# A change to a kernel

A Trainium2 kernel in raw Bass. Each change is traced through the code before it is run; then its result is given, and at the end why.

## The inputs

From the reference program:

~~~python
D_MODEL = 2048
BATCH = 1
SEQ = 256
DEPTH = 2
MEM_TOKENS = 256
EPS = 1e-6
ROPE_THETA = 10000.0
Q_BLOCK = 128
MLA_HEADS = D_MODEL // 256
QK_NOPE_DIM = 128
QK_ROPE_DIM = 64
QK_HEAD_DIM = QK_NOPE_DIM + QK_ROPE_DIM
V_HEAD_DIM = 128
Q_LORA_RANK = D_MODEL // 4
KV_LORA_RANK = D_MODEL // 8
MLA_WIDTH = MLA_HEADS * V_HEAD_DIM
CONV_WIDTH = D_MODEL // 4
CONV_K = 3
MEM_HEADS = 4
MEM_HEAD_DIM = D_MODEL // 16
MEM_WIDTH = MEM_HEADS * MEM_HEAD_DIM
MIX_WIDTH = MLA_WIDTH + CONV_WIDTH + MEM_WIDTH
IN_SPLITS = (Q_LORA_RANK, KV_LORA_RANK, QK_ROPE_DIM, CONV_WIDTH, CONV_WIDTH, CONV_WIDTH, MEM_WIDTH, MIX_WIDTH)
IN_COLS = Q_LORA_RANK + KV_LORA_RANK + QK_ROPE_DIM + 3 * CONV_WIDTH + MEM_WIDTH + MIX_WIDTH
DEPTH_2 = 1
GRID_W = 64
CTX_LEN = 256
N_MIXERS = 3
N_MOD = 6
MLP_HIDDEN = 4 * D_MODEL
NORM_EPS = 1e-6
FNET_GROUPS = 8
FNET_GROUP_DIM = D_MODEL // FNET_GROUPS
HGRN_EXPAND = 128
HGRN_HEADS = D_MODEL // HGRN_EXPAND
HGRN_DK = HGRN_EXPAND
HGRN_CHUNK = 16
def setup_inputs(seed=0):
    out = dict(first_inputs(seed))
    for name, value in second_inputs(seed + 1).items():
        if name != "x":
            out[name + "_2"] = value
    return out
def setup_inputs(seed=0):
    import zlib
    import numpy as np
    out = dict(_drawn_inputs(seed))
    spreads = {}
    factors = {'q_norm_g': 8.0, 'kv_norm_g': 8.0, 'mem_norm_g': 8.0, 'b_mod_2': 6.4, 'norm_g_2': 4.31}
    for name, (base, spread) in spreads.items():
        noise = np.random.default_rng([zlib.crc32(name.encode()), seed]).standard_normal(out[name].shape)
        drawn = base * np.exp(spread * noise) if base else spread * noise
        out[name] = __import__('jax').numpy.asarray(drawn.astype(out[name].dtype))
    for name, factor in factors.items():
        out[name] = (out[name] * factor).astype(out[name].dtype)
    return out
~~~

## The kernel

This version passes the check below. Parts that the changes do not touch are left out, as marked.

~~~python
from contextlib import ExitStack
import concourse.bass as bass
from concourse import mybir
F32 = mybir.dt.float32
F32R = mybir.dt.float32r
I32 = mybir.dt.int32
BF16 = mybir.dt.bfloat16
ALU = mybir.AluOpType
ACT = mybir.ActivationFunctionType
AX_X = mybir.AxisListType.X
P = 128
D = 2048
SEQ = 256
MT = SEQ // P
KT = D // P
DEPTH = 2
HEADS, NOPE, ROPE, VD = 8, 128, 64, 128
QHEAD = NOPE + ROPE
QL, KVL = 512, 256
QLT, KVT = QL // P, KVL // P
CW = 512
CT = CW // P
MH = 4
EPS = 1e-6
NMOD = 6
MODCOLS = NMOD * D
C_Q = 0
C_KV = C_Q + QL
C_GB = C_KV + KVL + ROPE
C_GC = C_GB + CW
C_XIN = C_GC + CW
C_QM = C_XIN + CW
C_GATE = C_QM + MH * P
UNITW = 2048
RAW = 4
HIR = 4
AHEAD = 3
GROUPS = (
# ... lines 39 to 44 left out
NG = len(GROUPS)
UNIT_AT = [sum(g[3] for g in GROUPS[:i]) for i in range(NG + 1)]
LU = UNIT_AT[-1]
LH = 2 * LU
H_AT = [2 * u for u in UNIT_AT]
G_OF = {name: i for i, name in reversed(list(enumerate(g[0] for g in GROUPS)))}
ENDED = {H_AT[g + 1]: g for g in range(NG)}
MK_END = H_AT[1] - 2
assert LU % RAW == 0 and LH % HIR == 0 and NG % 2 == 1
FN_H = DEPTH * LH
ML_H = FN_H + 32
END_H = ML_H + 4 * 64
def acc_of(g):
    return (g + 1) % 2
def group_of(s):
    return max(g for g in range(NG) if H_AT[g] <= s)
ACT_READS = [g for g in range(NG) if GROUPS[g][1] != "FP"]
DVE_READS = [g for g in range(NG) if GROUPS[g][0] in ("mem", "uq", "wo") or GROUPS[g][1] == "FP"]
PAIRED = [g for g in range(NG) if GROUPS[g][1] == "FP"]
def act_reads(l, g):
    return l * len(ACT_READS) + sum(r <= g for r in ACT_READS)
def dve_reads(l, g):
    return l * len(DVE_READS) + sum(r <= g for r in DVE_READS)
ACT0, DVE0 = act_reads(DEPTH - 1, NG - 1), dve_reads(DEPTH - 1, NG - 1)
DVE1 = DVE0 + 4
BY_TOKEN = (FN_H - 8, ML_H - 8, END_H - 8)
def free_after(step):
    late = any(s + 4 <= step < s + 8 for s in BY_TOKEN)
    return step - (2 if late else 1) * HIR + 1
def stage_end(step):
    return min(s + 8 for s in BY_TOKEN if step < s + 8)
GATE_PART = (2, 0, 1, 3)
QK_AT = [59 + 3 * h for h in range(HEADS)] + [84 + 3 * h for h in range(MH)]
NH = HEADS + MH
PT_LAG, PV_LAG = 4, 6
NORM_LAG, T_LAG, HI_LAG, KPE_LAG = 2, 4, 5, 6
C_CONV = 2 * KT + QLT + KVT
G_CONST = C_CONV + 3 * CT + 10
X_SQ_AT = (6, 2)
X_N_AT = (9, 5)
X_T_AT = (11, 9)
LAT_AT = (H_AT[G_OF["qlat"] + 1], H_AT[G_OF["kvlat"] + 1])
MSQ_AT = (0, 1, 2, 3)
MSUM_AT, MROW_AT = 5, 8
MEM_AT = {f: 4 * (f // 4 - 1) + f % 4 // 2 for f in range(4, KT)}
MEM_HEAD = {f: LH - 10 + 2 * f for f in range(4)}
MOD_PASS = ((0, 4, 0), (2 * D, 2, 64), (3 * D, 4, 96), (5 * D, 2, 160))
MOD_UNITS = 192
MRING = 3
MOD_LEAD = 4
M3_BUSY = {q + PV_LAG for q in QK_AT}
HEAVY = ({21, 24, 26, 28, 30, 31, 32, 33, 39, 40, 41, 42, 44, 46, 48, 49, 51, 52, 54, 55, 56, 63} | set(range(64, 69)) | {72, 77, 84, 91, 98, 119, 126, 133}
         | {e + i for e in (88, 96, 104, 112) for i in range(2)} | {120, 128, 136})
def mod_slots():
    for l in range(DEPTH):
        for s in range(LH):
            if (18 <= s < 139 and s not in HEAVY or l and s in (3, 6, 7)) and l * LH + s < BY_TOKEN[0] - 3:
                yield l * LH + s
    for s in range(1, 22):
        if s % 8:
            yield FN_H + s
    for q in range(2):
        for s in range(64):
            if s % 8 in (2, 3, 5, 6) and (q or s > 8):
                yield ML_H + 64 * q + s
def may_sum(step):
    if step < FN_H:
        s = step % LH
        return 18 <= s < LH - 1 and s not in M3_BUSY and s - 1 not in M3_BUSY and step < BY_TOKEN[0] - 1
    if step < ML_H:
        return step < BY_TOKEN[1] - 1
    return 37 <= (step - ML_H) % 64 <= 44
MOD_LAST = [p[2] for p in MOD_PASS[1:]] + [MOD_UNITS]
def pass_of(j):
    return max(c for c, p in enumerate(MOD_PASS) if p[2] <= j)
def mod_plan():
    units, sums, free = {}, {}, -1
    for step in mod_slots():
        if len(units) == MOD_UNITS or step <= free:
            continue
        units[step] = len(units)
        if len(units) in MOD_LAST:
            free = step + 2
            while not may_sum(free):
                free += 1
            sums[free] = MOD_LAST.index(len(units))
    return units, sums
MOD_AT, MOD_SUM = mod_plan()
assert len(MOD_AT) == MOD_UNITS and len(MOD_SUM) == len(MOD_PASS)
MOD_END = {c: step for step, c in MOD_SUM.items()}
CV_AT = 6
GATE_ROW = (114, 116, 118, 121)
assert MOD_END[1] < LH + GATE_ROW[0] and MOD_END[2] < BY_TOKEN[1]
PI = 3.1415925
INV_TURN = 0.15915494309189535
ROUNDER = 12582912.0
TURN_PARTS = (6.28125, 0.001934051513671875, 1.255422830581665e-06, 2.430840251310684e-10)
def half_of(step):
    if step >= FN_H:
        return 1024
    g = GROUPS[group_of(step % LH)]
    return g[2] * g[4] // 2
def build_program(nc, x, memt, positions, small, w_in, w_uq, w_ukv, w_mk, w_mv, w_o, post_g,
                  consts, rope_c, dft, cvec, bmod, ng2, w_mod, w_fnet, w_mlp_in, w_mlp_out, out):
    scratch = nc.dram_tensor("mod_rows", [2 * KT, P], F32).ap()
    ctx = ExitStack()
    with ctx:
        origin = nc.sbuf_base + (-nc.sbuf_base) % 64
        def at(name, shape, kb, dt=F32):
            return nc.alloc_sbuf_tensor_at(name, shape, dt, offset=origin + int(kb * 1024))
        def sem(name):
            return ctx.enter_context(nc.semaphore(name))
        H = at("H", [P, 2, KT, SEQ], 0, F32R)
        Y = at("Y", [P, 2, KT, SEQ], 32, F32R)
        Hhi, Hlo, Yhi, Ylo = H[:, 0], H[:, 1], Y[:, 0], Y[:, 1]
        raw = [at(f"raw{i}", [P, UNITW], 64 + 8 * i) for i in range(RAW)]
        wlo = [at(f"wlo{i}", [P, UNITW], 64 + 8 * i, F32R) for i in range(RAW)]
        whi = [at(f"whi{i}", [P, UNITW // 2], 96 + 4 * i, F32R) for i in range(HIR)]
        X = at("X", [P, MT, D], 112)
        A = 128
# ... lines 165 to 170 left out
        U = at("U", [P, CT, SEQ + 2], A + 6)
# ... lines 172 to 175 left out
        O = at("O", [P, KT, SEQ], A + 12)
        xn = at("xn", [P, MT, D], A + 12)
        csx = at("csx", [P, MT, 2 * SEQ], A + 36)
        otok = at("otok", [P, MT, D], A + 12)
        qpe = at("qpe", [P, HEADS // 2, SEQ], A + 28)
        kn = at("kn", [P, HEADS, SEQ], A + 32)
        qn = at("qn", [P, MT, QL], A + 32)
        kvn = at("kvn", [P, MT, KVL + 2 * ROPE], A + 36)
        swap = at("swap", [P, SEQ], A + 38)
        qr = at("qr", [P, HEADS, SEQ], 32, F32R)
        krh = at("krh", [P, SEQ], A + 40, F32R)
        krl = at("krl", [P, SEQ], A + 41, F32R)
        kr = at("kr", [P, SEQ], A + 41)
        V = at("V", [P, MT, HEADS * VD], A + 42)
        sqlat = at("sqlat", [P, MT, QL], A + 42, BF16)
        mkT = at("mkT", [P, MH, SEQ], A + 50)
        mv = at("mv", [P, MT, MH * P], A + 54)
        cosT = at("cosT", [P, SEQ], A + 58)
        sinT = at("sinT", [P, SEQ], A + 59)
        mrow = at("mrow", [P, SEQ], A + 60)
        pos = at("pos", [P, SEQ], A + 46, I32)
        ang = at("ang", [P, 2, SEQ], A + 47)
        mrot = at("mrot", [P, MT, P], A + 45)
        memx = at("memx", [P, KT, SEQ], 48)
        msq = at("msq", [P, KT, SEQ], 32)
        memh = at("memh", [P, 8, SEQ], A + 28, F32R)
        meml = at("meml", [P, 8, SEQ], A + 36, F32R)
        post = at("post", [P, D], A + 44)
        AB = at("AB", [P, KT, SEQ], 32)
        pq = at("pq", [P, 2, 2, SEQ], 48)
        mix = at("mix", [P, 2, 2, SEQ], 52)
        rowb = at("rowb", [P, D], A + 52)
        cross = at("cross", [P, CT, SEQ], A + 4)
        xhalf = [at(f"xhalf{i}", [P, 2, SEQ], 60 + 2 * i) for i in range(2)]
        pre = at("pre", [P, CT, SEQ], A + 28)
        sqr = at("sqr", [P, CT, SEQ], A + 32)
        vtmp = at("vtmp", [P, 4, SEQ], A + 36)
        fin = at("fin", [P, MT, D], A + 36)
        modw = [at(f"modw{i}", [P, 1024], A + 61 + 4 * i) for i in range(MRING)]
        modacc = at("modacc", [P, 1024], A + 73)
        cs = at("cs", [P, MT, 2 * SEQ], A + 32)
        early = [at(f"early{i}", [P, 4, 1024], kb, F32R) for i, kb in enumerate((0, 32, 0))]
        m = A + 77
        ident = at("ident", [P, P], m)
        ones = at("ones", [P, 8], m + 0.5)
        sel = at("sel", [P, 8], m + 0.53125)
        gs = at("gs", [P, G_CONST], m + 0.5625)
        alike = at("alike", [P, 6 * P], 32)
        modT = at("modT", [P, NMOD * KT], m + 0.8125)
        ngs = at("ngs", [P, 4 * KT], m + 1.1875)
        R = at("R", [P, 2 * KT], m + 1.4375)
        A1 = at("A1", [P, KT], m + 1.5625)
        S1 = at("S1", [P, KT], m + 1.625)
        A2 = at("A2", [P, KT], m + 1.6875)
        cv = at("cv", [P, 3 * KT], m + 1.75)
        ropev = at("ropev", [P, 2], m + 1.9375)
        sc = at("sc", [P, 96], m + 1.96875)
        SS, MS, RS = 0, 4, 8
        LS, LM, LR = 12, 16, 20
        NM, RSUM, RINV = 24, 28, 32
        OM, OR = 46, 48
        POW, EPSC, MX = 50, 52, 54
        PS, PN, XP, XN = 64, 5, 80, 3
        cvx = at("cvx", [P, 96], m + 2.34375)
        assert origin + (m + 2.71875) * 1024 <= nc.sbuf_top
        banks = ctx.enter_context(nc.psum_tensor("banks", [P, 8, 512], F32))
        flat_banks = banks.rearrange("p b n -> p (b n)")
        acc = [flat_banks[:, 1024 * i:1024 * (i + 1)] for i in range(2)]
        M = [banks[:, 4 + i, :] for i in range(4)]
        pair = [flat_banks[:, 1024 * i:1024 * (i + 1)] for i in range(4)]
        MODCOL = 480
        def bank(g):
            return banks[:, g, :]
        raw_in = [sem(f"raw_in{i}") for i in range(RAW)]
        first_in = sem("first_in")
        hi_ready, lo_ready, half_used = sem("hi_ready"), sem("lo_ready"), sem("half_used")
        acc_act, acc_dve = sem("acc_act"), sem("acc_dve")
        ident_in, x_in, small_in, post_in = map(sem, ("ident_in", "x_in", "small_in", "post_in"))
        mem_in = [sem(f"mem_in{i}") for i in range(4)]
        memr_in = [sem(f"memr_in{i}") for i in range(2)]
        vec_in, rope_in, c_in, dft_in = map(sem, ("vec_in", "rope_in", "c_in", "dft_in"))
        ones_set, pow_set = sem("ones_set"), sem("pow_set")
        rope_step, ang_ready, sin_ready, c_exp, cv_step = map(sem, ("rope_step", "ang_ready", "sin_ready", "c_exp", "cv_step"))
        sq_step, pool_step = sem("sq_step"), sem("pool_step")
        mem_sq, mem_add, mem_sum, mem_ss, mem_rstd, mem_rot, mem_T, mem_row, mem_hi, mem_lo = map(sem, (
            "mem_sq", "mem_add", "mem_sum", "mem_ss", "mem_rstd", "mem_rot", "mem_T", "mem_row", "mem_hi", "mem_lo"))
        x_ss, x_rstd, x_xn, x_T, x_hi, x_lo = map(sem, ("x_ss", "x_rstd", "x_xn", "x_T", "x_hi", "x_lo"))
        LN = ("ss", "rstd", "norm", "T", "hi", "lo")
        lat = [{n: sem(f"{w}_{n}") for n in LN} for w in ("q", "kv")]
        rope_hi, rope_lo = sem("rope_hi"), sem("rope_lo")
        kpe_T, swap_in, rope_prod, rope_out, conv_step = map(sem, ("kpe_T", "swap_in", "rope_prod", "rope_out", "conv_step"))
        S_ready, mx_ready, nm_ready, exp_ready, inv_ready, P_ready, PT_done, PT_out, PV_done, o_out = map(sem, (
            "S_ready", "mx_ready", "nm_ready", "exp_ready", "inv_ready", "P_ready", "PT_done", "PT_out", "PV_done", "o_out"))
        g_tanh, y_val, y_hi, y_lo = map(sem, ("g_tanh", "y_val", "y_hi", "y_lo"))
        row_sq, o_ms, o_rstd, x_new, x_ms = map(sem, ("row_sq", "o_ms", "o_rstd", "x_new", "x_ms"))
        mod_in = [sem(f"mod_in{i}") for i in range(MRING)]
        mod_used, mod_T, mod_out = map(sem, ("mod_used", "mod_T", "mod_out"))
        r_ready, r_T, rows_ready, rows_out = map(sem, ("r_ready", "r_T", "rows_ready", "rows_out"))
        row_in = [sem(f"row_in{i}") for i in range(2)]
        token_done, row_out, x_part = map(sem, ("token_done", "row_out", "x_part"))
        csx_ready, ab_ps, ab_out, ab_val, f_ps, f_pq, f_mix, f_hi, f_lo = map(sem, (
            "csx_ready", "ab_ps", "ab_out", "ab_val", "f_ps", "f_pq", "f_mix", "f_hi", "f_lo"))
        x2_xn, x2_T, x2_val, x2_hi, x2_lo = map(sem, ("x2_xn", "x2_T", "x2_val", "x2_hi", "x2_lo"))
        x_copied, x_sum, conv_in, conv_out = map(sem, ("x_copied", "x_sum", "conv_in", "conv_out"))
        sel_set, cv_T, cv_ready = sem("sel_set"), sem("cv_T"), sem("cv_ready")
        first_hi, first_lo, mem_first = sem("first_hi"), sem("first_lo"), sem("mem_first")
        m_cross, m_pre, m_sq, m_hi, m_lo = map(sem, ("m_cross", "m_pre", "m_sq", "m_hi", "m_lo"))
        fin_step, stored = sem("fin_step"), sem("stored")
        def flat(ap):
            return ap.rearrange("p h n -> p (h n)")
        def load_unit(sp, u, dst, src):
            if u >= RAW:
                sp.wait_ge(half_used, 2 * (u - RAW) + 2)
            sp.dma_start(dst, src).then_inc(raw_in[u % RAW], 16)
        def loaded(step):
            u = step // 2
            return (first_in, 16) if step == 0 else (raw_in[u % RAW], 16 * (u // RAW + 1))
        def weight_rows(w, k0, nk, c0, n):
            return w[k0 * P:(k0 + nk) * P, c0:c0 + n].rearrange("(k p) n -> p k n", p=P)
        def slot(u, nk, n):
            return raw[u % RAW][:, 0:nk * n].rearrange("p (k n) -> p k n", k=nk)
        def hi_part(step, n):
            for i, s in enumerate(BY_TOKEN):
                if s <= step < s + 4:
                    return early[i][:, step - s, 0:n]
            return whi[step % HIR][:, 0:n]
        def split_hi(act, step):
            u, n = step // 2, half_of(step)
            arrived, n_in = loaded(step)
            act.wait_ge(arrived, n_in)
            if step >= HIR:
                act.wait_ge(half_used, free_after(step))
            nc.scalar.activation(hi_part(step, n), raw[u % RAW][:, (step % 2) * n:(step % 2) * n + n],
                                 ACT.Copy).then_inc(hi_ready, 1)
        def split_lo(dve, step):
            u, n = step // 2, half_of(step)
            dve.wait_ge(hi_ready, step + 1)
            part = slice((step % 2) * n, (step % 2) * n + n)
            nc.vector.tensor_tensor(wlo[u % RAW][:, part], raw[u % RAW][:, part],
                                    hi_part(step, n).bitcast(F32), ALU.subtract).then_inc(lo_ready, 1)
        def mm(o, a, b, start, stop):
            return nc.tensor.matmul(o, a, b, start=start, stop=stop, skip_group_check=True)
        def halves(step, width, nk):
            n = nk * width
            hi = hi_part(step, n).rearrange("p (k n) -> p k n", n=width)
            lo = wlo[step // 2 % RAW][:, (step % 2) * n:(step % 2) * n + n].rearrange("p (k n) -> p k n", n=width)
            return hi, lo
        def fm_half(step, ps, act_in, cols, k0, nk, first, last, width, only=None):
            hi, lo = halves(step, width, nk)
            ah, al = act_in
            for kk in only or range(nk):
                k = k0 + kk
                for t, col in enumerate(cols):
                    o = ps[:, t * SEQ:(t + 1) * SEQ]
                    mm(o, col(hi[:, kk, :]), ah[:, k, :], first and kk == 0 and t % 2 == 0, False)
                    mm(o, col(hi[:, kk, :]), al[:, k, :], False, False)
                    w = mm(o, col(lo[:, kk, :]), ah[:, k, :], False, last and kk == nk - 1)
            return w
        def tm_half(step, ps, act_in, k0, nk, first, last, width, tokens=range(MT)):
            hi, lo = halves(step, width, nk)
            ah, al = act_in
            for kk in range(nk):
                k = k0 + kk
                for t in tokens:
                    o = ps[:, t * 512:t * 512 + width]
                    tok = slice(t * P, (t + 1) * P)
                    mm(o, ah[:, k, tok], hi[:, kk, :], first and kk == 0, False)
                    mm(o, ah[:, k, tok], lo[:, kk, :], False, False)
                    w = mm(o, al[:, k, tok], hi[:, kk, :], False, last and kk == nk - 1)
            return w
        def paired(l, g):
            return l * len(PAIRED) + PAIRED.index(g) + 1
        def fp_half(step, ps, k0, nk, first, last):
            hi, lo = halves(step, 256, nk)
            for kk in range(nk):
                k = k0 + kk
                for t in range(2):
                    cols = slice(t * P, (t + 1) * P)
                    mm(ps[:, 512 * t:512 * t + 512], hi[:, kk, cols], H[:, :, k, :], first and kk == 0, False)
                    w = mm(ps[:, 512 * t:512 * t + SEQ], lo[:, kk, cols], Hhi[:, k, :], False, last and kk == nk - 1)
            return w
        def pair_half(step, b0, k0, nk, first, last):
            hi, lo = halves(step, 512, nk)
            for kk in range(nk):
                k = k0 + kk
                for t in range(4):
                    cols = slice(t * P, (t + 1) * P)
                    mm(banks[:, b0 + t, :], hi[:, kk, cols], H[:, :, k, :], first and kk == 0, False)
                    w = mm(banks[:, b0 + t, 0:SEQ], lo[:, kk, cols], Hhi[:, k, :], False, last and kk == nk - 1)
            return w
        def ukv_half(step, ps, k, first, last):
            hi, lo = halves(step, 512, 1)
            fm_half(step, ps, (kvh, kvl), [lambda w: w[:, 0:NOPE], lambda w: w[:, 256:256 + NOPE]], k, 1, first, last, 512)
            def vcols(w):
                return w[:, 0, :].rearrange("p (h c) -> p h c", h=2)[:, :, NOPE:NOPE + VD]
            for t in range(MT):
                o = ps[:, 512 + t * SEQ:512 + (t + 1) * SEQ].rearrange("p (h c) -> p h c", h=2)
                tok = slice(t * P, (t + 1) * P)
                mm(o, kvh[:, k, tok], vcols(hi), first and t == 0, False)
                mm(o, kvh[:, k, tok], vcols(lo), False, False)
                w = mm(o, kvl[:, k, tok], vcols(hi), False, last)
            return w
        def latent_tile(w, k):
            return M[2 * w + k // 2][:, k % 2 * SEQ:(k % 2 + 1) * SEQ]
        def x2_place(f):
            return bank(4 + f // 2 % 4)[:, f % 2 * SEQ:(f % 2 + 1) * SEQ]
        four = [lambda w, t=t: w[:, t * P:(t + 1) * P] for t in range(4)]
        def mem_tile(l, f):
            return memx[:, f, :] if l == 0 else memr[:, f // 4 % 2, f % 4, :]
        def mod(i):
            return modT[:, i * KT:(i + 1) * KT]
        def ng(i):
            return ngs[:, i * KT:(i + 1) * KT]
        block = ctx.enter_context(nc.Block())
        @block.sync
        def _(sp):
            mem_w = (w_mk, w_mv)
            def load_mods(step):
                for s in (step, step + 1):
                    if s in MOD_AT:
                        j = MOD_AT[s]
                        if j >= MRING:
                            sp.wait_ge(mod_used, j - MRING + 1)
                        col, groups, j0 = MOD_PASS[pass_of(j)]
                        n, k = P // groups, (j - j0) * (P // groups)
                        sp.dma_start(modw[j % MRING][:, :], w_mod[k:k + n, col:col + 1024 * groups].rearrange(
                            "n (e c) -> n e c", e=groups)).then_inc(mod_in[j % MRING], 16)
            def load_mem(b):
                sp.dma_start(memr[:, b % 2, :, :], memt[4 * b:4 * b + 4].rearrange("k p n -> p k n")).then_inc(memr_in[b % 2], 16)
            def load_memx(b):
                sp.dma_start(memx[:, 4 * b:4 * b + 4, :], memt[4 * b:4 * b + 4].rearrange("k p n -> p k n")).then_inc(mem_in[b], 16)
            for i in range(2):
                sp.dma_start(memx[:, 2 * i:2 * i + 2, :], memt[2 * i:2 * i + 2].rearrange("k p n -> p k n")).then_inc((mem_first, mem_in[0])[i], 16)
                sp.dma_start(raw[0][:, 1024 * i:1024 * (i + 1)].rearrange("p (k n) -> p k n", k=2),
                             weight_rows(w_mk[0], 2 * i, 2, 0, 512)).then_inc((first_in, raw_in[0])[i], 16)
            for l in range(DEPTH):
                src = {"qlat": (w_in[l], C_Q), "kvlat": (w_in[l], C_KV), "gc": (w_in[l], C_GC), "uq": (w_uq[l], 0),
                       "ukv": (w_ukv[l], 0), "xin": (w_in[l], C_XIN), "gb": (w_in[l], C_GB), "qmem": (w_in[l], C_QM),
                       "gate": (w_in[l], C_GATE), "wo": (w_o[l], 0)}
                for g, (name, kind, width, units, nk) in enumerate(GROUPS):
                    for i in range(units):
                        at_unit = UNIT_AT[g] + i
                        u = l * LU + at_unit
                        if kind == "MEM":
                            if u:
                                load_unit(sp, u, slot(u, nk, width), weight_rows(mem_w[i % 2][l], i // 2 * nk, nk, 0, width))
                            if l == 0 and 1 <= i < 4:
                                load_memx(i)
                            if l == 0 and i == 3:
                                sp.dma_start(ident[:, :], consts).then_inc(ident_in, 16)
                                sp.dma_start(cv[:, 0:KT], cvec).then_inc(c_in, 16)
                                sp.dma_start(ropev[:, :], rope_c).then_inc(rope_in, 16)
                                sp.dma_start(pos[:, :], positions.partition_broadcast(P)).then_inc(rope_in, 16)
                                sp.dma_start(modT[:, :], bmod).then_inc(vec_in, 16)
                                sp.dma_start(ngs[:, :], ng2).then_inc(vec_in, 16)
                            if l == 0 and i == 4:
                                sp.dma_start(X[:, :, :], x.rearrange("(t p) d -> p t d", p=P)).then_inc(x_in, 16)
                            if l and at_unit in (2, 4):
                                b = at_unit // 2 + 1
                                sp.wait_ge(mem_lo, l * KT + 4 * (b - 1))
                                load_mem(b)
                        else:
                            w, c0 = src[name]
                            if name == "gate":
                                of = g - G_OF[name]
                                c0 = C_GATE + (2 * GATE_PART[of // 2] + of % 2 - of) * width
                            load_unit(sp, u, slot(u, nk, width),
                                      weight_rows(w, i * nk, nk, c0 + (g - G_OF[name]) * width, width))
                        load_mods(2 * u - MOD_LEAD)
                    if g == G_OF["wo"] - 1:
                        sp.wait_ge(o_out, l * NH + NH)
                        sp.wait_ge(conv_step, 12 * l + 12)
                        if l + 1 < DEPTH:
                            sp.dma_start(gs[:, :], small[l + 1]).then_inc(small_in, 16)
                        else:
                            sp.dma_start(cs[:, :, :], dft.rearrange("(t p) n -> p t n", p=P)).then_inc(dft_in, 16)
                        sp.dma_start(post[:, :], post_g[l:l + 1, :].partition_broadcast(P)).then_inc(post_in, 16)
                    if g == G_OF["wo"] + 1 and l + 1 < DEPTH:
                        sp.wait_ge(y_lo, l * 4 + 4)
                        load_mem(0)
                        load_mem(1)
            for i in range(4):
                u = FN_H // 2 + i
                load_unit(sp, u, slot(u, 4, 512), weight_rows(w_fnet, 4 * i, 4, 0, 512))
                load_mods(2 * u - MOD_LEAD)
            for n in range(1, 4):
                for i in range(4):
                    u = FN_H // 2 + 4 * n + i
                    load_unit(sp, u, slot(u, 4, 512), weight_rows(w_fnet, 4 * i, 4, 512 * n, 512))
                    load_mods(2 * u - MOD_LEAD)
            for q in range(4):
                for n in range(8):
                    for i in range(4):
                        u = ML_H // 2 + 32 * q + 4 * n + i
                        w = w_mlp_in[:, D * q:D * (q + 1)] if n < 4 else w_mlp_out[D * q:D * (q + 1), :]
                        load_unit(sp, u, slot(u, 4, 512), weight_rows(w, 4 * i, 4, 512 * (n % 4), 512))
                        load_mods(2 * u - MOD_LEAD)
            for i in range(2 * MT):
                sp.wait_ge(x_new, 10 + i + 1)
                t, c = i // 2, slice(i % 2 * (D // 2), (i % 2 + 1) * (D // 2))
                sp.dma_start(out[t * P:(t + 1) * P, c], X[:, t, c]).then_inc(stored, 16)
            sp.wait_ge(stored, 32 * MT)
        @block.gpsimd
        def _(pool):
            nc.gpsimd.memset(ones[:, :], 1.0).then_inc(ones_set, 1)
            nc.gpsimd.memset(sc[:, POW:POW + 2], -0.5).then_inc(pow_set, 1)
            nc.gpsimd.memset(sc[:, EPSC:EPSC + 2], EPS).then_inc(pow_set, 1)
            nc.gpsimd.memset(sc[:, PS:PS + 16], EPS).then_inc(pow_set, 1)
            nc.gpsimd.memset(sc[:, XP:XP + 8], EPS).then_inc(pow_set, 1)
            pool.wait_ge(pow_set, 4)
            n_rstd = iter(range(1, 99))
            def power(m0, r0, done, n=1):
                nc.gpsimd.tensor_tensor(sc[:, r0:r0 + n], sc[:, m0:m0 + n], sc[:, POW:POW + n], ALU.pow).then_inc(done, 1)
            def rstd(s0, m0, r0, done):
                nc.gpsimd.tensor_tensor(sc[:, m0:m0 + 2], sc[:, s0:s0 + 2], sc[:, EPSC:EPSC + 2], ALU.add).then_inc(pool_step, 1)
                pool.wait_ge(pool_step, next(n_rstd))
                power(m0, r0, done, 2)
            for l in range(DEPTH):
                if l:
                    pool.wait_ge(o_ms, l)
                    power(OM, OR, o_rstd, 2)
                if l == 0:
                    pool.wait_ge(mem_ss, 1)
                    rstd(SS, MS, RS, mem_rstd)
                pool.wait_ge(x_ss, l + 1)
                rstd(SS + 2, MS + 2, RS + 2, x_rstd)
                for i in range(2):
                    pool.wait_ge(lat[i]["ss"], l + 1)
                    rstd(LS + 2 * i, LM + 2 * i, LR + 2 * i, lat[i]["rstd"])
            for stage in range(3):
                for t in range(MT):
                    pool.wait_ge(o_ms, DEPTH - 1 + 2 * stage + t + 1)
                    power(OM + t, OR + t, o_rstd)
                    if stage < 2:
                        pool.wait_ge(x_ms, 2 * stage + t + 1)
                        power(MS + 2 + t, RS + 2 + t, x_rstd)
        @block.scalar
        def _(act):
            def square(t, n):
                nc.scalar.activation(junk[:, :], X[:, t, :], ACT.Square, scale=D ** -0.5,
                                     accum_out=sc[:, SS + 2 + t:SS + 3 + t]).then_inc(sq_step, 1)
                act.wait_ge(sq_step, n)
            def row_square(tile, n, t):
                q = junk[:, t * 512 + 1024 * (n % 2):(t + 1) * 512 + 1024 * (n % 2)]
                nc.scalar.activation(q, tile, ACT.Square, scale=D ** -0.5,
                                     accum_out=sc[:, PS + PN * t + n:PS + PN * t + n + 1]).then_inc(row_sq, 1)
            def row_squares(tiles, n):
                for t in range(MT):
                    row_square(tiles[t], n, t)
            def x_squares(stage, t):
                for c in range(2):
                    act.wait_ge(x_new, 2 + 4 * stage + 2 * t + c + 1)
                    nc.scalar.activation(junk[:, 1024 * c:1024 * (c + 1)], X[:, t, 1024 * c:1024 * (c + 1)], ACT.Square, scale=D ** -0.5,
                                         accum_out=sc[:, XP + XN * t + c:XP + XN * t + c + 1]).then_inc(x_part, 1)
                act.wait_ge(x_part, 4 * stage + 2 * t + 2)
            def token_end(stage, t):
                if t == 0:
                    act.wait_ge(token_done, stage + 1)
                else:
                    act.wait_ge(half_used, BY_TOKEN[stage] + 8)
            def round_mem(l, f):
                if l == 0:
                    act.wait_ge(mem_first if f < 2 else mem_in[f // 4], 16)
                else:
                    act.wait_ge(memr_in[f // 4 % 2], 16 * (f // 8 + 1))
                if f >= 8:
                    act.wait_ge(half_used, l * LH + 4 * (f // 4 - 2) + 3 + f % 4 // 2)
                nc.scalar.activation(memh[:, f % 8, :], mem_tile(l, f), ACT.Copy,
                                     scale=gs[:, KT + f:KT + f + 1]).then_inc(mem_hi, 1)
            act.dma_start(gs[:, :], small[0]).then_inc(small_in, 16)
            act.wait_ge(ones_set, 1)
            act.wait_ge(pow_set, 4)
            nc.scalar.activation(junk[:, 0:8], ones[:, :], ACT.Copy)
            act.wait_ge(small_in, 16)
            round_mem(0, 0)
            act.wait_ge(first_in, 16)
            nc.scalar.activation(whi[0][:, 0:512], raw[0][:, 0:512], ACT.Copy).then_inc(first_hi, 1)
            round_mem(0, 1)
            nc.scalar.activation(whi[0][:, 512:1024], raw[0][:, 512:1024], ACT.Copy).then_inc(hi_ready, 1)
            for f in range(2, 4):
                round_mem(0, f)
            split_hi(act, 1)
            split_hi(act, 2)
            def write_row(i):
                act.wait_ge(rows_ready, i + 1)
                act.dma_start(scratch[i * KT:(i + 1) * KT, :], rows[i][:, :]).then_inc(rows_out, 16)
            def spread_row(i):
                part = scratch[i * KT:(i + 1) * KT, :]
                act.wait_ge(rows_out, 16 * i + 16)
                act.dma_start(rowb[:, :], part.rearrange("k p -> (k p)").partition_broadcast(P)).then_inc(row_in[i], 16)
            def rotary_hi(l, i):
                act.wait_ge(rope_out, l * 5 + i + 1)
                if i == 0:
                    nc.scalar.activation(krh[:, :], kr[:, :], ACT.Copy).then_inc(rope_hi, 1)
                else:
                    nc.scalar.activation(qr[0:64, 2 * i - 2, :], qpe[0:64, i - 1, :], ACT.Copy)
                    nc.scalar.activation(qr[64:128, 2 * i - 1, :], qpe[64:128, i - 1, :], ACT.Copy).then_inc(rope_hi, 1)
            def ended(act, l, g):
                name = GROUPS[g][0]
                a = acc[acc_of(g)]
                i = g - G_OF[name]
                act.wait_ge(half_used, l * LH + H_AT[g + 1])
                if name == "mem":
                    for t in range(MT):
                        w = nc.scalar.activation(mv[:, t, :], a[:, t * 512:(t + 1) * 512], ACT.Copy, scale=sc[:, RS + t:RS + t + 1])
                    w.then_inc(acc_act, 1)
                if name in ("qlat", "kvlat"):
                    w, n = (0, QL) if name == "qlat" else (1, KVL)
                    for t in range(MT):
                        i = nc.scalar.activation(sqlat[:, t, 0:n], a[:, t * 512:t * 512 + n], ACT.Square, scale=n ** -0.5,
                                                 accum_out=sc[:, LS + 2 * w + t:LS + 2 * w + t + 1])
                    i.then_inc(lat[w]["ss"], 1)
                if g in PAIRED:
                    if name == "gate" and i >= 2:
                        act.wait_ge(x_sum, 8 * l + i - 1)
                    if name == "qmem":
                        act.wait_ge(conv_out, 2 * l + i + 1)
                    nc.scalar.activation(xhalf[acc_of(g)][:, :, :], a.rearrange("p (t e n) -> p t e n", t=2, e=2)[:, :, 1, :],
                                         ACT.Copy).then_inc(x_copied, 1)
                if name == "uq":
                    rotary_hi(l, i)
                    for b in range(4):
                        w = nc.scalar.activation(swap[32 * b:32 * b + 32, :], a[32 * (b ^ 1):32 * (b ^ 1) + 32, 512:768], ACT.Copy)
                    w.then_inc(swap_in, 1)
                    nc.scalar.activation(flat(O[:, 2 * i:2 * i + 2, :]), a[:, 0:512], ACT.Copy).then_inc(acc_act, 1)
                if name == "ukv":
                    if i == 0:
                        rotary_hi(l, 4)
                    nc.scalar.activation(V[:, :, 256 * i:256 * i + 256],
                                         a[:, 512:1024].rearrange("p (t n) -> p t n", t=MT), ACT.Copy)
                    if i == 3:
                        act.wait_ge(rope_out, l * 5 + 5)
                    nc.scalar.activation(flat(kn[:, 2 * i:2 * i + 2, :]), a[:, 0:512], ACT.Copy).then_inc(acc_act, 1)
                if name == "wo":
                    row_squares([a[:, t * 512:(t + 1) * 512] for t in range(MT)], i)
                    act.wait_ge(row_sq, 2 * (4 * l + i) + 2)
                    act.sem_inc(acc_act, 1)
            def latent_normed(l, w):
                act.wait_ge(lat[w]["rstd"], l + 1)
                a = acc[acc_of(G_OF["qlat"] + w)]
                o, n = ((qn, QL), (kvn, KVL))[w]
                for t in range(MT):
                    i = nc.scalar.activation(o[:, t, 0:n], a[:, t * 512:t * 512 + n], ACT.Copy, scale=sc[:, LR + 2 * w + t:LR + 2 * w + t + 1])
                if w:
                    for t in range(MT):
                        i = nc.scalar.activation(kvn[:, t, n:].rearrange("p (e c) -> p e c", e=2),
                                                 a[:, t * 512 + n:t * 512 + n + ROPE].unsqueeze(1).broadcast_to([P, 2, ROPE]), ACT.Copy)
# ... lines 623 to 625 left out
            def latent_hi(l, w, nt):
                hi = (qlh, kvh)[w]
                for k in range(nt):
                    if k % 2 == 0:
                        act.wait_ge(lat[w]["T"], l * nt // 2 + k // 2 + 1)
                    r = (QLT if w else 0) + k
                    nc.scalar.activation(hi[:, k, :], latent_tile(w, k), ACT.Copy, scale=gs[:, 2 * KT + r:2 * KT + r + 1]).then_inc(lat[w]["hi"], 1)
# ... lines 633 to 754 left out
            for s in range(32):
                if FN_H + s + AHEAD < ML_H:
                    split_hi(act, FN_H + s + AHEAD)
                if s and s % 8 == 0:
                    n = s // 8 - 1
                    act.wait_ge(half_used, FN_H + s)
                    row_squares([acc[n % 2][:, t * 512:(t + 1) * 512] for t in range(MT)], n)
                    act.wait_ge(row_sq, 2 * (4 * DEPTH + n) + 2)
# ... lines 763 to 772 left out
            def x2_value(p):
                act.wait_ge(x2_T, p + 1)
                if p >= 2:
                    act.wait_ge(x2_lo, p - 1)
                for f in (2 * p, 2 * p + 1):
                    nc.scalar.activation(vtmp[:, f % 4, :], x2_place(f), ACT.Identity, scale=A2[:, f:f + 1],
                                         bias=modT[:, 3 * KT + f:3 * KT + f + 1]).then_inc(x2_val, 1)
            def x2_round(p):
                act.wait_ge(x2_val, 2 * p + 2)
                nc.scalar.activation(Hhi[:, 2 * p:2 * p + 2, :], vtmp[:, 2 * p % 4:2 * p % 4 + 2, :], ACT.Copy).then_inc(x2_hi, 1)
# ... lines 783 to 787 left out
            def whole_squares(j):
                act.wait_ge(acc_dve, DVE1 + 12 + j + 1)
                row_squares([otok[:, t, j * 512:(j + 1) * 512] for t in range(MT)], j)
            for q in range(4):
                base = ML_H + 64 * q
                for s in range(64):
# ... lines 794 to 800 left out
                    if s in (8, 16, 24, 32):
                        j = s // 8 - 1
                        act.wait_ge(half_used, base + s)
                        nc.scalar.activation(cross[:, :, :], banks[:, 4 * (j % 2):4 * (j % 2) + 4, SEQ:], ACT.Copy).then_inc(m_cross, 1)
                        act.wait_ge(m_sq, 4 * q + j + 1)
# ... lines 806 to 818 left out
        def _(dve):
            def tt(o, a, b, op):
                return nc.vector.tensor_tensor(o, a, b, op)
            def step(ins, n):
                ins.then_inc(rope_step, 1)
                dve.wait_ge(rope_step, n)
            n_rope = 5 + len(TURN_PARTS)
            def angles():
                dve.wait_ge(rope_in, 32)
                step(nc.vector.tensor_copy(ang[:, 1, :], pos[:, :]), 1)
                step(nc.vector.tensor_scalar(sinT[:, :], ang[:, 1, :], ropev[:, 0:1], None, ALU.mult), 2)
                step(nc.vector.tensor_scalar(cosT[:, :], sinT[:, :], INV_TURN, ROUNDER, ALU.mult, ALU.add), 3)
                step(nc.vector.tensor_scalar(cosT[:, :], cosT[:, :], ROUNDER, None, ALU.subtract), 4)
                for i, part in enumerate(TURN_PARTS):
                    step(nc.vector.scalar_tensor_tensor(sinT[:, :], cosT[:, :], -part, sinT[:, :], ALU.mult, ALU.add), 5 + i)
                step(nc.vector.tensor_scalar(ang[:, 0, :], sinT[:, :], -PI, PI, ALU.max, ALU.min), n_rope)
                nc.vector.tensor_scalar(ang[:, 1, :], ang[:, 0, :], 0.5, None, ALU.mult).then_inc(ang_ready, 1)
            def mem_rest(l, f):
                dve.wait_ge(mem_hi, l * KT + f + 1)
                nc.vector.scalar_tensor_tensor(meml[:, f % 8, :], mem_tile(l, f), gs[:, KT + f:KT + f + 1],
                                               memh[:, f % 8, :].bitcast(F32), ALU.mult, ALU.subtract).then_inc(mem_lo, 1)
            def residual(n):
                for t in range(MT):
                    nc.vector.scalar_tensor_tensor(X[:, t, :], otok[:, t, :], sc[:, OR + t:OR + t + 1], X[:, t, :],
                                                   ALU.mult, ALU.add).then_inc(x_new, 1)
                dve.wait_ge(x_new, 2 * n + 2)
            def token_residual(stage, t, a, gain):
                dve.wait_ge(row_sq, 2 * (4 * (DEPTH + stage) - 1) + t + 1)
                nc.vector.tensor_reduce(sc[:, OM + t:OM + t + 1], sc[:, PS + PN * t:PS + PN * t + PN], AX_X, ALU.add).then_inc(o_ms, 1)
                tt(otok[:, t, 1536:], a[:, t * 512:(t + 1) * 512], gain[:, 1536:], ALU.mult).then_inc(row_out, 1)
                dve.wait_ge(row_out, 2 * stage + t + 1)
                dve.wait_ge(o_rstd, DEPTH - 1 + 2 * stage + t + 1)
                for c in (slice(0, D // 2), slice(D // 2, D)):
                    nc.vector.scalar_tensor_tensor(X[:, t, c], otok[:, t, c], sc[:, OR + t:OR + t + 1], X[:, t, c],
                                                   ALU.mult, ALU.add).then_inc(x_new, 1)
            def token_norm(stage, t):
                dve.wait_ge(x_part, 4 * stage + 2 * t + 2)
                nc.vector.tensor_reduce(sc[:, MS + 2 + t:MS + 3 + t], sc[:, XP + XN * t:XP + XN * t + XN], AX_X, ALU.add).then_inc(x_ms, 1)
                dve.wait_ge(x_rstd, DEPTH + 2 * stage + t + 1)
            def scaled_rows(a, gain, n, squared):
                for t in range(MT):
                    dve.wait_ge(row_sq, squared + t + 1)
                    w = tt(otok[:, t, n * 512:(n + 1) * 512], a[:, t * 512:(t + 1) * 512], gain[:, n * 512:(n + 1) * 512], ALU.mult)
                return w
            def row_sums():
                return nc.vector.tensor_reduce(sc[:, OM:OM + 2], sc[:, PS:PS + MT * PN].rearrange("p (t n) -> p t n", t=MT), AX_X, ALU.add)
# ... lines 865 to 881 left out
            def mod_added(at_step):
                if at_step - 1 in MOD_SUM:
                    c = MOD_SUM[at_step - 1]
                    col, groups, _ = MOD_PASS[c]
                    dve.wait_ge(mod_T, c + 1)
                    cols = modT[:, col // P:col // P + 8 * groups].rearrange("p (e t) -> p e t", e=groups)
                    tt(cols, M[3][:, MODCOL:MODCOL + 8 * groups].rearrange("p (t e) -> p e t", e=groups), cols, ALU.add).then_inc(mod_out, 1)
            def mod_step(at_step):
                if at_step in MOD_AT:
                    mod_unit(at_step)
# ... lines 892 to 901 left out
            def wo_ended(l, i):
                dve.wait_ge(post_in, 16 * l + 16)
                scaled_rows(acc[acc_of(G_OF["wo"] + i)], post, i, 2 * (4 * l + i)).then_inc(acc_dve, 1)
# ... lines 905 to 925 left out
            def halves_of(g):
                return acc[acc_of(g)].rearrange("p (t e n) -> p t e n", t=2, e=2)[:, :, 0, :]
            def rotary_lo(l, i):
                dve.wait_ge(rope_hi, l * 5 + i + 1)
                if i == 0:
                    w = tt(krl[:, :], kr[:, :], krh[:, :].bitcast(F32), ALU.subtract)
                else:
                    tt(qr[64:128, 2 * i - 2, :], qpe[0:64, i - 1, :], qr[0:64, 2 * i - 2, :].bitcast(F32), ALU.subtract)
                    w = tt(qr[0:64, 2 * i - 1, :], qpe[64:128, i - 1, :], qr[64:128, 2 * i - 1, :].bitcast(F32), ALU.subtract)
                w.then_inc(rope_lo, 1)
            def ended(l, g):
# ... lines 937 to 941 left out
                if g in DVE_READS and name != "mem":
                    dve.wait_ge(half_used, l * LH + H_AT[g + 1])
                if name == "uq":
                    rotary_lo(l, i)
# ... lines 946 to 980 left out
            def latent_rest(l, w, nt):
                lo, hi = ((qll, qlh), (kvl, kvh))[w]
                for k in range(nt):
                    if k % 2 == 0:
                        dve.wait_ge(lat[w]["hi"], l * nt + k + 2)
                    r = (QLT if w else 0) + k
                    i = nc.vector.scalar_tensor_tensor(lo[:, k, :], latent_tile(w, k), gs[:, 2 * KT + r:2 * KT + r + 1],
                                                       hi[:, k, :].bitcast(F32), ALU.mult, ALU.subtract)
                i.then_inc(lat[w]["lo"], 1)
            def rotary_keys(l):
                dve.wait_ge(swap_in, 5 * l + 1)
                tt(kr[:, :], M[0][:, 0:SEQ], cosT[:, :], ALU.mult)
                tt(swap[:, :], swap[:, :], sinT[:, :], ALU.mult).then_inc(rope_prod, 1)
                dve.wait_ge(rope_prod, 5 * l + 1)
                tt(kr[:, :], kr[:, :], swap[:, :], ALU.add).then_inc(rope_out, 1)
                dve.wait_ge(rope_out, 5 * l + 1)
            for l in range(DEPTH):
                base = l * LH
                for s in range(LH):
# ... lines 1000 to 1069 left out
                    if s == MK_END:
                        dve.wait_ge(half_used, base + s)
                        dve.wait_ge(mem_row, 1)
                        tt(mkT[:, :, :], acc[0].rearrange("p (t n) -> p t n", n=SEQ),
# ... lines 1074 to 1160 left out
            def x2_rest(p):
                dve.wait_ge(x2_hi, p + 1)
                tt(Hlo[:, 2 * p:2 * p + 2, :], vtmp[:, 2 * p % 4:2 * p % 4 + 2, :], Hhi[:, 2 * p:2 * p + 2, :].bitcast(F32),
                   ALU.subtract).then_inc(x2_lo, 1)
# ... lines 1165 to 1168 left out
            def final_gain(j):
                if j == 0:
                    dve.wait_ge(row_in[1], 16)
                dve.wait_ge(acc_dve, DVE1 + 12 + j + 1)
                for t in range(MT):
                    c = slice(j * 512, (j + 1) * 512)
                    w = tt(fin[:, t, c], otok[:, t, c], rowb[:, c], ALU.mult)
                w.then_inc(fin_step, 1)
            for q in range(4):
                base = ML_H + 64 * q
                for s in range(65 if q < 3 else 64):
# ... lines 1180 to 1203 left out
                    if s in (40, 48, 56, 64):
                        j = s // 8 - 5
                        dve.wait_ge(half_used, base + s)
                        part = otok[:, :, j * 512:(j + 1) * 512]
                        mine = pair[j].rearrange("p (t n) -> p t n", t=MT)
# ... lines 1209 to 1216 left out
            for t in range(MT):
                if t == 0:
                    dve.wait_ge(token_done, 3)
                else:
                    dve.wait_ge(half_used, END_H)
                tt(otok[:, t, c], pair[3][:, t * 512:(t + 1) * 512], otok[:, t, c], ALU.add).then_inc(row_out, 1)
                dve.wait_ge(row_out, 4 + t + 1)
# ... lines 1224 to 1232 left out
        def _(pe):
            pe.wait_ge(ones_set, 1)
            def sums_read(at_step):
                n = sum(t < at_step for t in MOD_SUM)
                if n:
                    pe.wait_ge(mod_out, n)
            def mod_sums(at_step):
                c = MOD_SUM[at_step]
                groups = MOD_PASS[c][1]
                pe.wait_ge(mod_used, MOD_LAST[c])
                pe.wait_ge(sel_set, 1)
                own = sel[:, 0:4] if groups == 4 else sel[:, 4:6]
                for t in range(8):
                    i = mm(M[3][:, MODCOL + groups * t:MODCOL + groups * (t + 1)], modacc[:, t * P:(t + 1) * P], own, True, True)
                i.then_inc(mod_T, 1)
            for l in range(DEPTH):
                base = l * LH
                for s in range(LH if l + 1 < DEPTH else LH - 8):
# ... lines 1251 to 1358 left out
                    if name == "mem":
# ... lines 1360 to 1364 left out
                        if step == 0:
# ... lines 1366 to 1369 left out
                            pe.wait_ge(lo_ready, 1)
                            fm_half(step, acc[0], (memh, meml), four, 0, n, False, False, width, [1]).then_inc(half_used, 1)
                            continue
                        pe.wait_ge(mem_lo, l * KT + k0 + n)
# ... lines 1374 to 1376 left out
                        else:
                            w = fm_half(step, acc[0], (memh, meml), four, k0 % 8, n, k0 == 0, k0 + n == KT, width)
                        w.then_inc(half_used, 1)
                        continue
                    if first and g == 1:
# ... lines 1382 to 1404 left out
                    else:
                        w = ukv_half(step, a, k0, first, last)
                    w.then_inc(half_used, 1)
            def by_token(stage, ps, act_in):
                for t in range(MT):
                    for i in range(8):
# ... lines 1411 to 1416 left out
                        if t:
                            w.then_inc(half_used, 1)
                        elif i == 7:
                            w.then_inc(token_done, 1)
# ... lines 1421 to 1448 left out
            for s in range(24):
# ... lines 1450 to 1461 left out
                pe.wait_ge(lo_ready, step + 1)
                tm_half(step, acc[n % 2], (Hhi, Hlo), 2 * (s % 8), 2, s % 8 == 0, s % 8 == 7, 512).then_inc(half_used, 1)
            def x2_tile(f, t):
                return nc.tensor.transpose(x2_place(f)[:, t * P:(t + 1) * P], xn[:, t, f * P:(f + 1) * P], ident[:, :])
# ... lines 1466 to 1476 left out
            for q in range(4):
                for s in range(64 if q < 3 else 56):
# ... lines 1479 to 1509 left out
                    else:
                        w = tm_half(step, pair[n - 4], (Yhi, Ylo), k0, 2, k0 == 0, k0 == 14, 512)
                    w.then_inc(half_used, 1)
                    if q == 0 and s < 4:
                        pe.wait_ge(x2_xn, 2 * MT)
# ... lines 1515 to 1521 left out
def kernel(**inputs):
# ... lines 1523 to 1526 left out
    def fm(v):
        return np.ascontiguousarray(np.moveaxis(v.reshape(*v.shape[:-1], -1, P), -1, -2))
    pad = np.zeros((DEPTH, P, G_CONST - C_CONV - 3 * CT), np.float32)
    conv = np.moveaxis(a["conv_w"].reshape(DEPTH, 3, CT, P), (1, 2, 3), (3, 2, 1)).reshape(DEPTH, P, 3 * CT)
# ... lines 1531 to 1534 left out
    sign = np.tile(np.repeat(np.array([-1.0, 1.0], np.float32), half), 2)
    rope_c = np.stack([np.tile(freq, P // half), sign], axis=1).astype(np.float32)
# ... lines 1537 to 1541 left out
    arrays = {
        "x": a["x"][0], "memt": a["mem"][0].T.reshape(KT, P, SEQ),
        "positions": a["positions"].reshape(SEQ), "small": np.ascontiguousarray(small),
        "w_in": a["w_in"], "w_uq": uq, "w_ukv": a["w_ukv"], "w_mk": a["w_mk"], "w_mv": a["w_mv"], "w_o": a["w_o"],
        "post_g": a["post_norm_g"], "consts": np.eye(P, dtype=np.float32), "rope_c": rope_c, "dft": dft,
        "cvec": fm(a["c_2"][0]), "bmod": fm(a["b_mod_2"][0]),
# ... lines 1548 to 1552 left out
    aps = {k: nc.dram_tensor(f"in_{k}", v.shape, mybir.dt.from_np(v.dtype), kind="ExternalInput").ap() for k, v in arrays.items()}
    out = nc.dram_tensor("out_0", [SEQ, D], F32, kind="ExternalOutput").ap()
# ... lines 1555 to 1558 left out
~~~

## The check

Each version is built for the chip and then run in the instruction-level simulator with its race detector on. The run must end, and the outputs must be finite and agree with the reference within bounds. A version can fail by a data race, a semaphore race, a deadlock, NaN or inf, wrong values, a read of memory that it has not written, or a refusal by the build. The simulator fills memory that was never written with NaN and refuses most reads of bytes that still belong to an earlier tile.

## Change 1, to the kernel above

~~~diff
--- before.py
+++ after.py
@@ -246,8 +246,7 @@
         MODCOL = 480
         def bank(g):
             return banks[:, g, :]
-        raw_in = [sem(f"raw_in{i}") for i in range(RAW)]
-        first_in = sem("first_in")
+        raw_in = [[sem(f"raw_in{i}_{j}") for j in range(2)] for i in range(RAW)]
         hi_ready, lo_ready, half_used = sem("hi_ready"), sem("lo_ready"), sem("half_used")
         acc_act, acc_dve = sem("acc_act"), sem("acc_dve")
         ident_in, x_in, small_in, post_in = map(sem, ("ident_in", "x_in", "small_in", "post_in"))
@@ -284,12 +283,14 @@
         def flat(ap):
             return ap.rearrange("p h n -> p (h n)")
         def load_unit(sp, u, dst, src):
-            if u >= RAW:
-                sp.wait_ge(half_used, 2 * (u - RAW) + 2)
-            sp.dma_start(dst, src).then_inc(raw_in[u % RAW], 16)
+            n = dst.shape[1] // 2
+            for j in range(2):
+                if u >= RAW:
+                    sp.wait_ge(half_used, 2 * (u - RAW) + j + 1)
+                sp.dma_start(dst[:, j * n:(j + 1) * n, :], src[:, j * n:(j + 1) * n, :]).then_inc(raw_in[u % RAW][j], 16)
         def loaded(step):
             u = step // 2
-            return (first_in, 16) if step == 0 else (raw_in[u % RAW], 16 * (u // RAW + 1))
+            return raw_in[u % RAW][step % 2], 16 * (u // RAW + 1)
         def weight_rows(w, k0, nk, c0, n):
             return w[k0 * P:(k0 + nk) * P, c0:c0 + n].rearrange("(k p) n -> p k n", p=P)
         def slot(u, nk, n):
@@ -407,7 +408,7 @@
             for i in range(2):
                 sp.dma_start(memx[:, 2 * i:2 * i + 2, :], memt[2 * i:2 * i + 2].rearrange("k p n -> p k n")).then_inc((mem_first, mem_in[0])[i], 16)
                 sp.dma_start(raw[0][:, 1024 * i:1024 * (i + 1)].rearrange("p (k n) -> p k n", k=2),
-                             weight_rows(w_mk[0], 2 * i, 2, 0, 512)).then_inc((first_in, raw_in[0])[i], 16)
+                             weight_rows(w_mk[0], 2 * i, 2, 0, 512)).then_inc(raw_in[0][i], 16)
             for l in range(DEPTH):
                 src = {"qlat": (w_in[l], C_Q), "kvlat": (w_in[l], C_KV), "gc": (w_in[l], C_GC), "uq": (w_uq[l], 0),
                        "ukv": (w_ukv[l], 0), "xin": (w_in[l], C_XIN), "gb": (w_in[l], C_GB), "qmem": (w_in[l], C_QM),
@@ -548,7 +549,7 @@
             nc.scalar.activation(junk[:, 0:8], ones[:, :], ACT.Copy)
             act.wait_ge(small_in, 16)
             round_mem(0, 0)
-            act.wait_ge(first_in, 16)
+            act.wait_ge(raw_in[0][0], 16)
             nc.scalar.activation(whi[0][:, 0:512], raw[0][:, 0:512], ACT.Copy).then_inc(first_hi, 1)
             round_mem(0, 1)
             nc.scalar.activation(whi[0][:, 512:1024], raw[0][:, 512:1024], ACT.Copy).then_inc(hi_ready, 1)
~~~

### Trace

1. The diff, in order.
 - Hunk 1: `raw_in` goes from four semaphores to a 4 x 2 nest, one per slot and half; `first_in` is removed.
 - Hunk 2: `load_unit` issues two DMAs per unit, one per half of axis 1 of `dst`, each behind its own `half_used` wait and incrementing `raw_in[u % RAW][j]`. `loaded` returns the semaphore of the step's half.
 - Hunk 3: the two start DMAs into `raw[0]` increment `raw_in[0][0]` and `raw_in[0][1]`.
 - Hunk 4: ScalarE's first wait on a weight load moves from `first_in` to `raw_in[0][0]`, value 16.
 No buffer, bank or SBUF size changes.

2. Semaphore budget. Five semaphores become eight. Counting the printed names: 8 for raw, 3 for hi/lo/half_used, 2 acc, 4 for ident/x/small/post, 6 mem/memr, 4 vec group, 2 set, 5 rope/cv, 2 step, 10 mem_*, 6 x_*, 12 lat, 2 rope hi/lo, 5 kpe group, 10 attention, 4 y, 5 row, 3 mod_in, 3 mod, 4 rows, 2 row_in, 3 token, 9 fourier, 5 x2, 4 x_copied group, 3 sel group, 3 first group, 5 m_*, 2 final. That gives 136. Three more fit in the 256 on the core that the Trainium skill's overview states, of which some are reserved.

3. Does the cut at `n = dst.shape[1] // 2` fall where the readers cut? The readers take `raw[u % RAW][:, (step % 2) * n:...]` with n from `half_of`, which is `g[2] * g[4] // 2`, or width times nk over two. `slot` is `[P, nk, width]`, contiguous, so `dst[:, 0:nk//2, :]` covers columns 0 to nk*width/2 when nk is even. In the late stages `slot(u, 4, 512)` gives n = 2, halves 0:1024 and 1024:2048, and `half_of` gives 1024. The two agree there.

4. Could some group have odd nk, so that `// 2` drops a k-tile? The GROUPS table is left out. The reader closes it: `halves` does `rearrange("p (k n) -> p k n", n=width)` on each half with whole k-tiles, and `ukv_half` calls `halves(step, 512, 1)`, so a ukv unit holds two tiles, half 0 being `dst[:, 0:1, :]` and half 1 `dst[:, 1:2, :]`. A half that is a whole number of tiles makes nk even. The source is sliced on the same axis with the same bounds, from `weight_rows` of shape `[P, nk, n]`, so rows and destination stay matched.

5. Reuse of a half. `raw` and `wlo` share addresses, so the DMA of unit u half j overwrites what ScalarE reads, VectorE rewrites in place and TensorE reads for step 2(u-4)+j. The new wait is `half_used >= 2 * (u - RAW) + j + 1`.
 - u = 4, j = 0: waits for 1, after step 0. Half 1 waits for 2, after step 1.
 - u = 50: 93 and 94, after steps 92 and 93, the halves of unit 46.
 - Last MLP unit, u = END_H/2 - 1: the waits are END_H-9 and END_H-8, after steps END_H-10 and END_H-9, both before the last by-token block.
 The wait admits a write to half j only, and step 2(u-4)+j reads only columns `(step % 2) * n` onward.

6. Does `half_used` = s+1 mean that step s has finished reading its low part? Previously a slot was released only on an even count, so an odd count is now load-bearing. In each printed branch the increment rides on `w`, the last matmul of the step, and the skill says that matmuls start and complete in program order. The branches whose lines are left out are not visible. But `free_after(step)` already returns step-3 in the ordinary case, releasing `whi[step % HIR]` after step-4 with odd counts too, and the high and low parts of a step are read by the same interleaved loop. `fp_half`, `pair_half`, `fm_half`, `tm_half` and `ukv_half` all show that mix. Releasing the low part at the same count therefore has the same basis in what the matmuls read.

7. The early step 0. It issues matmuls on both k-tiles, ending with `fm_half(..., [1]).then_inc(half_used, 1)`, after `lo_ready` 1. The count 1 comes after every read of half 0, whose columns are 0:1024. Unit 4's half 0 then lands there while step 1 reads columns 1024:2048. If unit 4's half width were smaller, it would still lie inside 0:1024.

8. That raises a sharper question: slots change width between groups. Can the new half 0 of a narrow-to-wide change reach into the old half 1, still being read? Example: old unit from kvlat, width 320. With nk = 4 its half is 640 columns: old half 0 is 0:640, old half 1 is 640:1280. A new unit with half 1024 has half 0 at 0:1024, which covers 640:1024 of the old half 1. The new wait for j = 0 is 2(u-4)+1, meaning only the old half 0 is released.

9. Is that transition real? `GROUPS` is left out, yet widths are fixed by other lines. The latent group reads `n:n + ROPE` of a 512-wide bank, so kvlat is 320 wide; UNITW = 2048 allows at most nk = 6, and even nk dividing 16 tiles gives 4 or 2, so a half is 640 or 320 columns. ukv has half 512 (`halves(step, 512, 1)`). uq reads 0:512 and 512:768 of `a` as feature tiles of 256, so three column tiles, width 384; with QLT = 4, nk is at most 4, half 768 or 384. Paired groups are 256 wide with unprinted nk; later groups include `wo`. mem is 512 by nk 4, half 1024, since step 0 has two tiles.

10. Every old unit below half 1024 is replaced four units later. The wo, FNet and MLP units have half 1024 (or wo at most that), and somewhere after kvlat, uq and ukv the half must grow: ukv at 512 cannot last, because four ukv groups of one unit each (KVT = 2 tiles, two per unit) are followed in the slot ring by other groups' units. With each ukv unit u0, unit u0+4 is a different group unless it too is ukv. The four ukv groups (i up to 3) take four units, so u0+4 is never ukv if they are adjacent; were they spaced, the last ukv still has a successor. The layer ends in `wo` and then FNet at 1024, so a growing transition exists in any ordering.

11. Run it with one: old half 512, new half 1024. Step s = 2(u-4) finishes, `half_used` = s+1, and SP issues the DMA into columns 0:1024. Old step s+1 has low part in `wlo[...][:, 512:1024]`, and TensorE may be reading it; no wait orders the DMA after it. The wait for s+2 precedes only the second DMA. The old code waited for `2 * (u - RAW) + 2` before any byte. Could another wait on SP raise the order? `load_mods` waits on `mod_used`, VectorE's count, for an earlier modulation unit; no wait on step s+1 appears in `load_unit` ahead of the first DMA. SP's previous unit waited only for 2(u-5)+2 = s. So the overlap is unordered.

12. Back to the counts. `raw_in[0][0]` receives 16 at unit 0 and 32 at unit 4; `loaded(8)` asks for 32 on it. Each increment is behind the use of the previous one, so no wait is met by two DMAs. ScalarE's first wait on it, at 16, is met by the first start DMA. SP's waits never exceed the old ones, so no cycle is added.

13. Weighing. The counts, shapes and startup hold. The fault is the boundary between unit shapes: the release of a half is counted in steps, but its bytes depend on the group's width. On every growing transition the first DMA writes columns that step s+1 still reads, unordered. A race detector would flag this regardless of timing; wrong values would come second if the DMA landed early. The residual doubt is the unseen group table. Forecast: a data race on a `raw`/`wlo` slot.

Verdict before the run: it fails with a data race (chance of passing: 6 in 100).

### Result

The version failed with a data race.

~~~text
RaceCondition: Single-core race (core 0)
WRITE(raw0_51) without proper synchronization with prior op READ(wlo0_55) which is PE instruction #443, but this WRITE is only synchronized with PE instructions through #438. The current op is SDMA packets on HWDGE queue of SP (qSPDynamicHW) engines 0,1,2,3,4,5,6,7,8,9,10,11,12,13,14,15 (#51 on engine 0).
Prior Instruction I-7849 :  PE Matmult out=[dt.float32@banks_set+1536:[[4096, 128], [1, 320]]] in=[dt.float32r@wlo0_55_set+640:[[2048, 128], [1, 320]], dt.float32r@H_49_set+640:[[8192, 128], [1, 128]]] start_tensor_calc=False stop_tensor_calc=False tile_size=(128, 128) tile_position=(0, 0) 
Current Instruction I-221 :  SP DMACopy wait:S[half_used]>=25 out=[dt.float32@raw0_51_set:[[2048, 128], [256, 4], [1, 256]]] in=[dt.float32@in_w_in_set+1344:[[4928, 128], [630784, 4], [1, 256]]] queue=qSPDynamicHW mode=Copy oob_is_err=True cce_op=AluOpType.bypass single_packet=False ant_dge_precooked=True  update:S[raw_in0_0]+=16
  F
~~~

## Trying a fix

Steps 8 and 11 found it. SP's count of 25 is u = 16, j = 0, a `gc` half of 4 x 256 columns; PE's read at 640, 320 wide, belongs to step 25 of unit 12. Growing halves must await both old steps.

~~~diff
--- before.py
+++ after.py
@@ -287,5 +287,6 @@
             for j in range(2):
                 if u >= RAW:
-                    sp.wait_ge(half_used, 2 * (u - RAW) + j + 1)
+                    grows = half_of(2 * u) > half_of(2 * (u - RAW))
+                    sp.wait_ge(half_used, 2 * (u - RAW) + (2 if j or grows else 1))
                 sp.dma_start(dst[:, j * n:(j + 1) * n, :], src[:, j * n:(j + 1) * n, :]).then_inc(raw_in[u % RAW][j], 16)
         def loaded(step):
~~~

Where the new half is wider, both DMAs now wait for the whole old unit; for unit 16 that is 26. Elsewhere the first DMA stays inside the old first half. No wait exceeds the original unit wait, so no cycle is added, and the `raw_in` counts are unchanged. The remaining risk is a left-out TensorE branch whose odd count of `half_used` comes before its last read; the reuse of `whi` makes that unlikely. Chance of passing: 91 in 100.

The patched version passed the check.

The run bears out the cause, and the patch cures it: where the half grows, the first DMA waits until both old steps are done, unit 16 at 26. It gives up only the early first DMA at those changes of shape and keeps it elsewhere; every unit is still loaded in two halves. The odd counts passed too, left-out branches included. The printed lines show no other place to mend. The patched version was not run on a chip.

## Why change 1 failed

The deciding rule comes from the code: a half's release count covers bytes set by the old unit's half size, `width` times `nk` over two, while the write's bytes are set by the new unit's half size.

Before the change, `2 * (u - RAW) + 2` stood ahead of any byte of the slot, so the half sizes did not matter.

A chip could be harmed too: the Trainium skill's page "Trainium Architecture — The Big Picture" says that the engines run in parallel and synchronize only through semaphores, and no wait covers step 25.

The trace in hindsight. Steps 8 and 11 decided it: step 8 derived the overlap that the run reported, and step 11 the missing wait. Step 11's own example used an old half of 512; the reported pair had one of 640. Step 13 named only the group's width, but `nk` counts as well: in the reported pair the tiles narrow from 320 to 256 columns while the half grows from 640 to 1024, as the tiles per half rise from 2 to 4. For that pair the previous unit's second wait, `2(u-5)+2`, is 24 and adds no order. The group order and nk, left out in `GROUPS`, were argued around in steps 9 and 10, and the message settles them for this pair. Step 6 rested partly on unprinted branches; the patched version still uses odd counts and passed. The semaphore total of 136 recounts. Step 5's closing argument, that the wait admits a write to half j only, fails where the new half is wider than the old one; step 8 made that correction.

To carry over. When a slot's release is split into parts counted separately, compare each new write's byte range with the old occupant's ranges wherever the size of a part changes, be it by tile width or by tile count, since equal part numbers need not mean equal bytes.
